# A change to a kernel

A Trainium2 kernel in Tile for eight cores. Each change is traced through the code before it is run; then its result is given, and at the end why.

## The inputs

From the reference program:

~~~python
D_MODEL = 2048
BATCH = 1
SEQ = 512
DEPTH = 1
HEAD_DIM = 64
N_HEADS_TOTAL = D_MODEL // HEAD_DIM
N_HEADS_A = N_HEADS_TOTAL // 4
N_KV_A = N_HEADS_A // 4
N_HEADS_B = N_HEADS_TOTAL // 4
N_HEADS_C = N_HEADS_TOTAL // 2
BLOCK = 128
WINDOW_A = 128
DILATED_PAIRS = ((128, 1), (512, 4), (2048, 16))
N_BUCKETS = 32
T5_MAX_DIST = 2048
D_FF = 256 * (-(-(8 * D_MODEL // 3) // 256))
CONV_WIDTH = 3
EPS = 1e-6
NEG_INF = -1e30
A_Q = N_HEADS_A * HEAD_DIM
A_KV = N_KV_A * HEAD_DIM
B_W = N_HEADS_B * HEAD_DIM
C_W = N_HEADS_C * HEAD_DIM
IN_WIDTH = A_Q + 2 * A_KV + 3 * B_W + 3 * C_W
MIX_WIDTH = A_Q + B_W + C_W
kernel_name = "hymba_style_swa_stickbreak_dilated_convffn"
_drawn_inputs = setup_float32
def setup_float32(seed: int = 0) -> dict:
    key = jax.random.key(0)
    ks = jax.random.split(key, 20)
    f32 = jnp.float32
    def nrm(k, shape, scale):
        return jax.random.normal(k, shape, f32) * scale
    return {
        "x": nrm(ks[0], (BATCH, SEQ, D_MODEL), 1.0),
        "attn_norm": 1.0 + nrm(ks[1], (DEPTH, D_MODEL), 0.02),
        "w_in": nrm(ks[2], (DEPTH, D_MODEL, IN_WIDTH), D_MODEL ** -0.5),
        "a_q_gain": 1.0 + nrm(ks[3], (DEPTH, HEAD_DIM), 0.02),
        "a_k_gain": 1.0 + nrm(ks[4], (DEPTH, HEAD_DIM), 0.02),
        "a_sinks": nrm(ks[5], (DEPTH, N_HEADS_A), 0.5),
        "c_q_gain": 1.0 + nrm(ks[6], (DEPTH, HEAD_DIM), 0.02),
        "c_k_gain": 1.0 + nrm(ks[7], (DEPTH, HEAD_DIM), 0.02),
        "rel_bias_table": nrm(ks[8], (N_BUCKETS, N_HEADS_A + N_HEADS_C), 0.5),
        "mix_out_gain": 1.0 + nrm(ks[9], (DEPTH, MIX_WIDTH), 0.02),
        "w_out": nrm(ks[10], (DEPTH, MIX_WIDTH, D_MODEL), MIX_WIDTH ** -0.5),
        "ffn_norm": 1.0 + nrm(ks[11], (DEPTH, D_MODEL), 0.02),
        "w_up": nrm(ks[12], (DEPTH, D_MODEL, 2 * D_FF), D_MODEL ** -0.5),
        "conv_w": nrm(ks[13], (DEPTH, CONV_WIDTH, 2 * D_FF), CONV_WIDTH ** -0.5),
        "conv_b": nrm(ks[14], (DEPTH, 2 * D_FF), 0.02),
        "w_down": nrm(ks[15], (DEPTH, D_FF, D_MODEL), D_FF ** -0.5),
    }
def setup_float32(seed=0):
    import zlib
    import numpy as np
    out = dict(_drawn_inputs(seed))
    spreads = {}
    factors = {'a_q_gain': 6.564,
     'a_k_gain': 8.0,
     'a_sinks': 57.318,
     'c_q_gain': 5.033,
     'c_k_gain': 5.436,
     'mix_out_gain': 3.636,
     'ffn_norm': 5.068,
     'conv_b': 5.098}
    for name, (base, spread) in spreads.items():
        noise = np.random.default_rng([zlib.crc32(name.encode()), seed]).standard_normal(out[name].shape)
        drawn = base * np.exp(spread * noise) if base else spread * noise
        out[name] = __import__('jax').numpy.asarray(drawn.astype(out[name].dtype))
    for name, factor in factors.items():
        out[name] = (out[name] * factor).astype(out[name].dtype)
    return out
def setup_inputs():
    return {k: jnp.asarray(v).astype(jnp.bfloat16) for k, v in setup_float32(0).items()}
~~~

## The kernel

This version passes the check below. Parts that the changes do not touch are left out, as marked.

~~~python
import math
import numpy as np
import ml_dtypes
import concourse.bass as bass
import concourse.tile as tile
from concourse import mybir
F32, BF, HF = mybir.dt.float32, mybir.dt.bfloat16, mybir.dt.float16
ACT = mybir.ActivationFunctionType
OP = mybir.AluOpType
GROUP = [list(range(8))]
EIGHT = ("core_a", "core_b", "hbm")
EPS = 1e-6
def input_shard_spec():
    return {
        "w_out": (None, None, EIGHT),
        "w_down": (None, None, EIGHT),
        "a_sinks": (None, EIGHT),
        "ffn_norm": (None, EIGHT),
    }
def _bucket(d):
    d = np.maximum(d, 0)
    large = 16 + (np.log(np.maximum(d, 1).astype(np.float32) / np.float32(16)) / np.float32(math.log(128.0))
                  * np.float32(16)).astype(np.int32)
    return np.where(d < 16, d, np.minimum(large, 31))
# ... lines 25 to 48 left out
def kernel(tc, ins, outs):
# ... lines 50 to 57 left out
    with ExitStack() as top, ExitStack() as whole:
        pool = lambda **kw: top.enter_context(tc.tile_pool(**kw))
        cons = pool(name="cons", bufs=1)
        psum = top.enter_context(tc.psum_pool(name="psum", bufs=1))
        work = pool(name="work", bufs=3)
        def bank(tag, bufs):
            def get(shape, dt=F32):
                return psum.tile(shape, dt, name="p" + tag, tag=tag, bufs=bufs)
            return get
        pa, pb, pc = bank("a", 2), bank("b", 3), bank("c", 3)
        E = mybir.EngineType
        manual = lambda: tc.manual_schedule(engines={E.PE, E.Activation, E.DVE, E.Pool})
        def behind(ins, first, cls=mybir.DependencyClass.Sync):
            tc.add_manual_dep(ins.ins, first.ins.name, mybir.DependencyInfo(cls, mybir.DependencyReason.DATA),
                              reason="order")
        long = pool(name="long", bufs=1)
        attp = tc.tile_pool(name="att", bufs=1, side="right")
        att = attp.__enter__()
        p1 = tc.tile_pool(name="p1", bufs=1)
# ... lines 77 to 79 left out
        def load(**kw):
            paced.append(nc.sync.dma_start(**kw))
            if len(paced) > 3:
                behind(paced[-1], paced[-4])
            return paced[-1]
        z0 = long.tile([128, 12288], BF, name="z0", tag="z")
        xn = [z0[:, t * 2048:(t + 1) * 2048] for t in range(4)]
        an = cons.tile([16, 128], BF, name="an")
        c16 = cons.tile([128, 768], HF, name="c16")
        cbf = cons.tile([128, 384], BF, name="cbf")
        oh = cons.tile([32, 640], BF, name="oh")
        lm = cons.tile([3, 640], F32, name="lm")
        const = lambda tl, a, nm: nc.sync.dma_start(out=tl, in_=nc.inline_tensor(a, nm)[:, :])
        const(cbf[:, 0:128], cbn[:, 0:128].copy(), "cbt")
        nc.sync.dma_start(out=an[:], in_=ins["attn_norm"][0].rearrange("(k p) -> k p", p=128))
# ... lines 95 to 98 left out
        def load_in(name, *segs, step=16):
            w = p1c.tile([128, 16, sum(n for _, n in segs)], BF, name=name)
            dst = 0
            for src, n in segs:
                for k in range(0, 16, step):
                    load(out=w[:, k:k + step, dst:dst + n], in_=wv[:, k:k + step, bass.ds(src, n)])
                dst += n
            return w
        const(oh[:], ohn, "oht")
        const(lm[:], lmn, "lmt")
        w_cq = load_in("w_cq", (2304 + pid * 128, 128), step=8)
        const(cbf[:, 128:384], cbn[:, 128:384].copy(), "cbu")
        const(c16[:], c16n, "c16t")
        w_ck = load_in("w_ck", (3328 + pid * 128, 128), step=8)
        w_abq = load_in("w_abq", (pid * 64, 64), (768 + pid * 64, 64))
        w_abk = load_in("w_abk", (512 + kv * 64, 64), (1280 + pid * 64, 64))
        w_v = load_in("w_v", (4352 + pid * 128, 128), (640 + kv * 64, 64), (1792 + pid * 64, 64))
        wo = att.tile([128, 16, 256], BF, name="wo")
        w_out = ins["w_out"][0]
# ... lines 118 to 120 left out
        xres = att.tile([128, 4, 256], BF, name="xres")
        load(out=xres[:], in_=x[:, bass.ds(pid * 256, 256)].rearrange("(t p) c -> p t c", p=128))
        wuv = w_up.rearrange("(k p) c -> p k c", p=128)
        def load_up(w, dst, src, n, step=4):
            return [load(out=w[:, k:k + step, dst:dst + n], in_=wuv[:, k:k + step, bass.ds(src + pid * 704, n)])
                    for k in range(0, 16, step)]
        wu1 = long.tile([128, 16, 640], BF, name="wu1")
        load_up(wu1, 0, 0, 384)
        load_up(wu1, 384, 5632, 256)
        wu2 = long.tile([128, 16, 768], BF, name="wu2", tag="z")
        load_up(wu2, 0, 384, 320)
        ident, tri, ones, strict, big, flip = (c16[:, i * 128:(i + 1) * 128] for i in range(6))
        tab = cons.tile([32, 3], BF, name="tab")
        sm = cons.tile([36, 128], BF, name="sm")
        sink = cons.tile([128, 1], BF, name="sink")
        sinkf = cons.tile([128, 1], F32, name="sinkf")
        cv = cons.tile([8, 768], BF, name="cv")
        c32 = cons.tile([128, 256], F32, name="c32")
        identb, blk, ind = cbf[:, 0:128], cbf[:, 128:256], cbf[:, 256:384]
        ident32, ones32 = c32[:, 0:128], c32[:, 128:256]
        epsc = cons.tile([128, 1], F32, name="epsc")
        mhalf = cons.tile([128, 12], F32, name="mhalf")
        gan = cons.tile([128, 16], BF, name="gan")
        strip = att.tile([128, 3, 512], F32, name="strip")
        vec = cons.tile([3, 640], F32, name="vec")
        vecd = dram.tile([3, 640], F32, name="vecd")
        col = cons.tile([128, 36], F32, name="col")
        qg = cons.tile([128, 2], F32, name="qg")
        colv = cons.tile([128, 6, 8], F32, name="colv")
        mixv = cons.tile([128, 4], F32, name="mixv")
        xT = p1c.tile([128, 16, 512], BF, name="xT")
        kC = att.tile([128, 512], HF, name="kC")
        qC = [att.tile([128, 512], HF, name=f"qC{h}") for h in range(2)]
        kAB = att.tile([128, 512], HF, name="kAB")
        qA = att.tile([128, 512], HF, name="qA")
        qB = att.tile([128, 512], HF, name="qB")
        nqB = att.tile([128, 512], HF, name="nqB")
        v = att.tile([128, 4, 2, 256], HF, name="v")
        gCt = [att.tile([128, 8, 130], F32, name=f"gC{h}") for h in range(2)]
        gC = [g[:].bitcast(BF) for g in gCt]
        gABt = [att.tile([128, 8, 132], F32, name=f"gAB{h}") for h in range(2)]
        gAB = [g[:].bitcast(BF) for g in gABt]
        payCt = [att.tile([128, 130], F32, name=f"payC{h}") for h in range(2)]
        payABt = [att.tile([128, 132], F32, name=f"payAB{h}") for h in range(2)]
        sq2 = [att.tile([128, 256], BF, name=f"sq2{h}") for h in range(4)]
        payXt = [long.tile([128, 129], F32, name=f"payX{t}") for t in range(4)]
        gXt = [long.tile([128, 2, 8, 129], F32, name=f"gX{h}") for h in range(2)]
        gX = [g[:].bitcast(BF) for g in gXt]
        x1 = long.tile([128, 4, 256], F32, name="x1")
        spare = gXt[1][:].rearrange("p a b c -> p (a b c)")
        junk = spare[:, 0:1024].bitcast(BF)
        sp = [[att.tile([128, 256], HF, name=f"sp{h}{j}") for j in range(4)] for h in range(2)]
        aB = [[att.tile([128, 256], HF, name=f"aB{h}{j}") for j in range(4)] for h in range(2)]
        with manual():
            nc.scalar.preload_act_table_set("natural_log_exp_and_others")
            nc.vector.memset(sm[:], 0.0)
            nc.vector.memset(epsc[:], EPS)
            nc.vector.memset(mhalf[:], -0.5)
            rb_t = ins["rel_bias_table"]
            with nc.allow_non_contiguous_dma("three columns"):
                nc.gpsimd.dma_start(out=tab[:, 0:1], in_=rb_t[:, bass.ds(pidg, 1)])
                nc.gpsimd.dma_start(out=tab[:, 1:3], in_=rb_t[:, bass.ds(8 + pidg * 2, 2)])
            for row, nm in ((32, "c_q_gain"), (33, "c_k_gain"), (34, "a_q_gain"), (35, "a_k_gain")):
                nc.gpsimd.dma_start(out=sm[row:row + 1, 0:64], in_=ins[nm][0:1, :])
            nc.gpsimd.dma_start(out=sm[0:2, :], in_=ins["ffn_norm"][0].rearrange("(k p) -> k p", p=128))
            mg = ins["mix_out_gain"]
            nc.gpsimd.dma_start(out=sm[2:3, :], in_=mg[0:1, bass.ds(1024 + pidg * 128, 128)])
            for h in range(2):
                nc.gpsimd.dma_start(out=sm[3:4, 64 * h:64 * h + 64], in_=mg[0:1, bass.ds(512 * h + pidg * 64, 64)])
            nc.gpsimd.dma_start(out=sink[:], in_=ins["a_sinks"][0:1, 0:1].broadcast_to([128, 1]))
            nc.gpsimd.memset(qC[0][64:128], 0.0)
            nc.gpsimd.memset(qC[1][0:64], 0.0)
# ... lines 193 to 199 left out
            def keep_warm(n, a):
                for i in range(n):
                    nc.tensor.matmul(warm[:], lhsT=a[:, 0:128], rhs=a[:, 0:512], start=True, stop=True)
            keep_warm(8, zero)
            ssq = cons.tile([128, 4, 3], F32, name="ssq")
            def square(t, act, i, a, b):
                if act:
                    nc.scalar.activation(junk[:, a:b], xn[t][:, a:b], ACT.Square, accum_out=ssq[:, t, i:i + 1])
                else:
                    nc.vector.tensor_tensor_reduce(junk[:, a:b], xn[t][:, a:b], xn[t][:, a:b], 1.0, 0.0,
                                                   OP.mult, OP.add, ssq[:, t, i:i + 1])
            def turn_x(t, k0, act):
                ps = (pc if act else pa)([128, 8, 128], BF)
                for k in range(8):
                    nc.tensor.transpose(ps[:, k, :], xn[t][:, (k0 + k) * 128:(k0 + k + 1) * 128], identb)
                dst = xT[:, k0:k0 + 8, t * 128:(t + 1) * 128]
                if act:
                    nc.scalar.activation(dst, ps[:], ACT.Copy)
                else:
                    nc.vector.tensor_copy(dst, ps[:])
            def gain(e, w, k0, k1, a=0, b=128):
                e.tensor_tensor(w[:, k0:k1, a:b].bitcast(HF), w[:, k0:k1, a:b],
                                gan[:, k0:k1].unsqueeze(2).broadcast_to([128, k1 - k0, b - a]), OP.mult)
            for t in range(4):
                turn_x(t, 0, False)
                turn_x(t, 8, True)
                if t == 0:
                    ps = pb([128, 16], BF)
                    nc.tensor.transpose(ps[:], an[:], identb[0:16, 0:16])
                    nc.vector.tensor_copy(gan[:], ps[:])
                keep_warm(2 if t < 3 else 7, xn[0])
                if t < 3:
                    square(t, True, 0, 0, 512)
                    square(t, False, 1, 512, 768)
            one2 = cons.tile([2, 128], BF, name="one2")
            nc.vector.memset(one2[:], 1.0)
# ... lines 236 to 238 left out
            nc.vector.memset(ssq[:, 3, 1:2], 0.0)
            gain(nc.vector, w_cq, 0, 8)
            gain(nc.vector, w_cq, 8, 16)
            for a, b in ((0, 512), (512, 640)):
                ps = pb([3, b - a])
# ... lines 244 to 246 left out
            nc.gpsimd.dma_start(out=vecd[:], in_=vec[:])
            square(3, False, 2, 0, 768)
            gain(nc.vector, w_ck, 0, 8)
            gain(nc.vector, w_ck, 8, 16)
            val = cons.tile([128, 4, 2], F32, name="val")
            vhl = cons.tile([128, 4, 2, 2], BF, name="vhl")
            rows2 = spare[0:2, 1536:2048].bitcast(BF).rearrange("p (a b) -> p a b", a=2)
            rbc = spare[:, 1024:1536]
            def row_norms():
                m = work.tile([128, 4], F32, name="m", tag="w0", bufs=12)
                nc.vector.tensor_reduce(m[:], ssq[:], mybir.AxisListType.X, OP.add)
                nc.vector.tensor_scalar(m[:], m[:], 1.0 / 2048, EPS, OP.mult, OP.add)
                nc.vector.tensor_scalar(val[:, :, 0], m[:], EPS, None, OP.mult)
                ln = work.tile([128, 4], F32, name="ln", tag="w0", bufs=12)
                nc.scalar.activation(ln[:], m[:], ACT.Ln)
                nc.scalar.activation(val[:, :, 1], ln[:], ACT.Exp, scale=-0.5)
                nc.vector.tensor_copy(vhl[:, :, :, 0], val[:])
                nc.vector.tensor_tensor(vhl[:, :, :, 1], val[:], vhl[:, :, :, 0], OP.subtract)
            def row_turn():
                for i in range(2):
                    ps = pb([2, 512])
                    for t in range(4):
                        nc.tensor.matmul(ps[:, t * 128:(t + 1) * 128], lhsT=vhl[:, t, i, :], rhs=identb, start=True, stop=True)
                    nc.scalar.activation(rows2[:, i, :], ps[:], ACT.Copy)
            def row_spread():
                ps = pb([128, 512])
                nc.tensor.matmul(ps[:], lhsT=one2[:], rhs=rows2[:, 1, :], start=True, stop=True)
                nc.scalar.activation(rbc, ps[:], ACT.Copy)
# ... lines 275 to 280 left out
            class Proj:
                def __init__(self, w, lo, n, bank=pa):
                    self.w, self.k, self.n, self.ts = w, 0, n, slice(lo, lo + n)
                    self.ps = bank([128, n])
                def run(self, n):
                    for k in range(self.k, self.k + n):
                        nc.tensor.matmul(self.ps[:], lhsT=self.w[:, k, :].bitcast(HF), rhs=xT[:, k, self.ts], start=(k == 0), stop=(k == 15))
                    self.k += n
                def square(self, rows):
                    self.sq = work.tile([128, 512], BF, name="sq", tag="w1", bufs=8)
                    nc.scalar.activation(self.sq[0:rows, 0:self.n], self.ps[0:rows], ACT.Square)
                def norm(self, dst, gain, rows, rev):
                    n = self.n
                    ms = pc([128, n])
                    nc.tensor.matmul(ms[0:rows], lhsT=blk[0:rows, 0:rows], rhs=self.sq[0:rows, 0:n], start=True, stop=False)
                    nc.tensor.matmul(ms[0:rows], lhsT=one2[:, 0:rows], rhs=rows2[:, 0, self.ts], start=False, stop=True)
                    rs = work.tile([128, 512], F32, name="rs", tag="w2", bufs=5)
                    nc.scalar.activation(rs[0:rows, 0:n], ms[0:rows], ACT.Ln)
                    nc.scalar.activation(rs[0:rows, 0:n], rs[0:rows, 0:n], ACT.Exp, scale=-0.5)
                    for d, a, b in dst:
                        f = (lambda t: t.rearrange("p (i q) -> p i q", q=128)) if rev else (lambda t: t)
                        o = f(d[:, self.ts])[:, :, ::-1] if rev else d[:, self.ts]
                        nc.vector.scalar_tensor_tensor(o, f(self.ps[a:b]), gain[a:b], f(rs[a:b, 0:n]), OP.mult, OP.mult)
            class Soft:
                def __init__(self, q, k, strip_h, i, lo, sinks):
                    self.n = n = (i + 1 - lo) * 128
                    self.lo, self.i, self.sinks = lo, i, sinks
                    self.strip_h = strip_h
                    s = self.s = pb([128, n])
                    nc.tensor.matmul(s[:], lhsT=q[:, i * 128:(i + 1) * 128], rhs=k[:, lo * 128:(i + 1) * 128],
                                     start=True, stop=True)
                def exps(self):
                    n, s, sinks, strip_h = self.n, self.s, self.sinks, self.strip_h
                    neg = work.tile([128, 512], F32, name="neg", tag="w2", bufs=5)
                    st = self.st = work.tile([128, 4], F32, name="st", tag="w0", bufs=12)
                    nc.vector.tensor_tensor_reduce(neg[:, 0:n], s[:], strip_h[:, 512 - n:512], 1.0, -3e38, OP.add, OP.max, st[:, 0:1])
                    if sinks:
                        nc.vector.tensor_scalar(st[:, 1:2], st[:, 0:1], sinkf[:], -1.0, OP.max, OP.mult)
                    else:
                        nc.vector.tensor_scalar(st[:, 1:2], st[:, 0:1], -1.0, None, OP.mult)
                    p = self.p = work.tile([128, 512], HF, name="p", tag="w3", bufs=4)
                    nc.scalar.activation(p[:, 0:n], neg[:, 0:n], ACT.Exp, bias=st[:, 1:2], accum_out=st[:, 2:3])
                    if sinks:
                        nc.scalar.activation(st[:, 3:4], sinkf[:], ACT.Exp, bias=st[:, 1:2])
                def scale(self):
                    st = self.st
                    if self.sinks:
                        nc.vector.tensor_tensor(st[:, 2:3], st[:, 2:3], st[:, 3:4], OP.add)
                    ri = work.tile([128, 1], F32, name="ri", tag="w0", bufs=12)
                    nc.vector.reciprocal(ri[:], st[:, 2:3])
                    fr = self.fr = work.tile([128, 128], HF, name="fr", tag="w1", bufs=8)
                    nc.vector.tensor_scalar(fr[:], flip, ri[:], None, OP.mult)
                def turn(self):
                    p, n, fr = self.p, self.n, self.fr
                    self.ps = pc([128, n])
                    for j in range(n // 128):
                        nc.tensor.matmul(self.ps[:, j * 128:(j + 1) * 128], lhsT=p[:, j * 128:(j + 1) * 128], rhs=fr[:],
                                         start=True, stop=True)
                def keep(self, act):
                    self.pt = att.tile([128, self.n], HF, name="pt", tag=f"pt{self.n}", bufs=4)
                    if act:
                        nc.scalar.activation(self.pt[:], self.ps[:], ACT.Copy)
                    else:
                        nc.vector.tensor_copy(self.pt[:], self.ps[:])
            class Values:
                def __init__(self, t):
                    self.t = t
                    self.ps = pa([128, 2, 2, 64])
                    for k in range(16):
                        nc.tensor.matmul(self.ps[:].rearrange("p a b c -> p (a b c)"), lhsT=xT[:, k, t * 128:(t + 1) * 128],
                                         rhs=w_v[:, k, :].bitcast(HF), start=(k == 0), stop=(k == 15))
                def keep(self):
                    r = val[:, self.t, 1:2]
                    nc.vector.tensor_scalar(v[:, self.t, :, 0:64], self.ps[:, :, 0, :], r, None, OP.mult)
                    nc.scalar.activation(v[:, self.t, :, 192:256], self.ps[:, :, 1, :], ACT.Copy, scale=r)
            def span(hh, j):
                return max(hh * 256, j * 128), hh * 256 + 256
            def stick_z(hh, j):
                a, b = span(hh, j)
                z = pc([128, b - a])
                nc.tensor.matmul(z[:], lhsT=kAB[:, j * 128:(j + 1) * 128], rhs=qB[:, a:b], start=True, stop=True)
                return z
            def stick_l(hh, j, z):
                a, b = span(hh, j)
                az = work.tile([128, 512], F32, name="az", tag="w2", bufs=5)
                nc.scalar.activation(az[:, 0:b - a], z[:], ACT.Abs)
                nc.scalar.activation(az[:, 0:b - a], az[:, 0:b - a], ACT.Exp, scale=-1.0)
                nc.scalar.activation(az[:, 0:b - a], az[:, 0:b - a], ACT.Ln, bias=1.0)
                return az
            def stick_sp(hh, j, z, az):
                a, b = span(hh, j)
                o = a - hh * 256
                nc.vector.scalar_tensor_tensor(sp[hh][j][:, o:256], z[:], 0.0, az[:, 0:b - a], OP.max, OP.add)
                if j >= 2 * hh:
                    nc.vector.tensor_tensor(sp[hh][j][:, o:o + 128], sp[hh][j][:, o:o + 128], strict, OP.mult)
            def stick_e(hh, j):
                a, b = span(hh, j)
                o = a - hh * 256
                e = pb([128, 256])
                nc.tensor.matmul(e[:, o:256], lhsT=kAB[:, j * 128:(j + 1) * 128], rhs=nqB[:, a:b], start=True, stop=False)
                if j >= 2 * hh:
                    nc.tensor.matmul(e[:, o:o + 128], lhsT=ident, rhs=big, start=False, stop=False)
                for jj in range(j + 1, 2 * hh + 2):
                    oo = span(hh, jj)[0] - hh * 256
                    nc.tensor.matmul(e[:, oo:256], lhsT=ones, rhs=sp[hh][jj][:, oo:256], start=False, stop=False)
                nc.tensor.matmul(e[:, o:256], lhsT=tri, rhs=sp[hh][j][:, o:256], start=False, stop=True)
                nc.scalar.activation(aB[hh][j][:, o:256], e[:, o:256], ACT.Exp, scale=-1.0)
            cq = Proj(w_cq, 0, 512)
            gain(nc.gpsimd, w_abk, 0, 16)
            gain(nc.gpsimd, w_v, 0, 16)
            nc.gpsimd.dma_start(out=cv[0:6, 0:704],
                                in_=ins["conv_w"][0].rearrange("i (h c) -> (i h) c", h=2)[:, bass.ds(pidg * 704, 704)])
            nc.gpsimd.dma_start(out=cv[6:8, 0:704],
                                in_=ins["conv_b"].rearrange("o (h c) -> (o h) c", h=2)[:, bass.ds(pidg * 704, 704)])
            nc.gpsimd.tensor_copy(cv[:, 704:768], cv[:, 640:704])
            cq.run(16)
            row_norms()
            cq.square(128)
            ck = Proj(w_ck, 0, 512)
            gain(nc.vector, w_abq, 0, 8)
            gain(nc.vector, w_abq, 8, 16)
            ck.run(6)
            row_turn()
            ck.run(6)
            ps = pb([128, 36], BF)
            nc.tensor.transpose(ps[:], sm[:], identb[0:36, 0:36])
# ... lines 407 to 409 left out
            cq.norm([(qC[0][0:64], 0, 64), (qC[1][64:128], 64, 128)], qg[:, 0:1], 128, True)
            ck.run(4)
            ck.square(128)
            HALF = [slice(0, 256), slice(256, 512)]
            def finish_q(p, hh):
                hs = HALF[hh]
                nc.vector.scalar_tensor_tensor(qB[64:128, hs], p.ps[64:128], 0.125, rbc[64:128, hs], OP.mult, OP.mult)
                p.square(64)
            def finish_k(p, hh):
                hs = HALF[hh]
                nc.vector.tensor_tensor(kAB[64:128, hs], p.ps[64:128], rbc[64:128, hs], OP.mult)
                p.square(64)
            norm_q = lambda p: p.norm([(qA[0:64], 0, 64)], qg[:, 1:2], 64, True)
            norm_k = lambda p: p.norm([(kAB[0:64], 0, 64)], col[:, 35:36], 64, False)
            minus = lambda hh: nc.gpsimd.tensor_scalar(nqB[64:128, HALF[hh]], qB[64:128, HALF[hh]], -1.0, None, OP.mult)
            abq = Proj(w_abq, 0, 256, pb)
            abq.run(6)
            ck.norm([(kC, 0, 128)], col[:, 33:34], 128, False)
            abq.run(10)
            finish_q(abq, 0)
        if True:
            abk = Proj(w_abk, 0, 256)
            gain(nc.vector, w_v, 0, 16, 128, 192)
            gain(nc.vector, w_v, 0, 16, 192, 256)
            start_c = lambda i, h: lambda: Soft(qC[h], kC, strip[:, 1 + h, :], i, 0, False)
            start_a = lambda i: lambda: Soft(qA, kAB, strip[:, 0, :], i, max(0, i - 1), True)
            soft, start = [], [f for hh in range(2) for f in
                               [start_c(i, h) for i in (2 * hh, 2 * hh + 1) for h in range(2)] + [start_a(2 * hh), start_a(2 * hh + 1)]]
            def begin(u):
                if u < 12:
                    soft.append(start[u]())
            zs, ls = {}, {}
            begin(0)
            abk.run(8)
            soft[0].exps()
            norm_q(abq)
            begin(1)
            minus(0)
            abk.run(8)
            soft[1].exps()
            begin(2)
            soft[0].scale()
            sticks = [[(0, 1), (0, 0)], [], [(1, 3)], [(1, 2)], [(1, 1)], [(1, 0)]]
            def step(u, fill, n=None, early=False, mid=None):
                soft[u].turn()
                if u + 2 < 12:
                    soft[u + 2].exps()
                if early:
                    fill()
                begin(u + 3)
                if u + 1 < 12:
                    soft[u + 1].scale()
                if mid:
                    mid()
                if n is not None:
                    stage = lambda m: sticks[m] if 0 <= m < 6 else []
                    for s in stage(n):
                        zs[s] = stick_z(*s)
                    for s in stage(n - 2):
                        stick_sp(*s, zs[s], ls[s])
                    for s in stage(n - 1):
                        ls[s] = stick_l(*s, zs[s])
                    for s in stage(n - 3):
                        stick_e(*s)
                if not early:
                    fill()
                soft[u].keep(u % 3 == 1)
            vals = []
            def value(t):
                vals.append(Values(t))
                if len(vals) > 1:
                    vals[-2].keep()
            finish_k(abk, 0)
            step(0, lambda: value(0))
            norm_k(abk)
            step(1, lambda: value(1), early=True)
            abq1 = Proj(w_abq, 256, 256)
            step(2, lambda: abq1.run(16), 0)
            finish_q(abq1, 1)
            minus(1)
            vals[-1].keep()
        def mix_c(hh):
            o = pa([128, 256])
            for i in (0, 1):
                for h in range(2):
                    for j in range(2 * hh + i + 1):
                        nc.tensor.matmul(o[:, i * 128:(i + 1) * 128], lhsT=v[:, j, 0, h * 128:(h + 1) * 128],
                                         rhs=soft[6 * hh + 2 * i + h].pt[:, j * 128:(j + 1) * 128], start=(h == 0 and j == 0),
                                         stop=(h == 1 and j == 2 * hh + i))
            return o
        def mix_ab(hh):
            o = pa([128, 256])
            for i in (0, 1):
                q = 2 * hh + i
                for j in range(q + 1):
                    nc.tensor.matmul(o[:, i * 128:(i + 1) * 128], lhsT=v[:, j, 1, 128:256],
                                     rhs=aB[hh][j][:, i * 128:(i + 1) * 128], start=(j == 0), stop=False)
                lo = max(0, q - 1)
                for j in range(lo, q + 1):
                    nc.tensor.matmul(o[:, i * 128:(i + 1) * 128], lhsT=v[:, j, 1, 0:128],
                                     rhs=soft[6 * hh + 4 + i].pt[:, (j - lo) * 128:(j - lo + 1) * 128], start=False, stop=(j == q))
            return o
        def mixed(o, pay, gain, sq):
            nc.scalar.activation(sq[:], o[:], ACT.Square)
            nc.vector.tensor_scalar(pay[:, 0:128].bitcast(BF), o[:], gain, None, OP.mult)
        def send(cc, n, dst, src, stats, sq, width):
            if stats:
                st = pb([128, 2, width])
                for t in range(2):
                    nc.tensor.matmul(st[:, t, :], lhsT=sq[:, t * 128:(t + 1) * 128],
                                     rhs=ind[:, 0:2] if width == 2 else ind[:, 2:3], start=True, stop=True)
                nc.scalar.activation(src[:, 128:128 + 2 * width], st[:].rearrange("p a b -> p (a b)"), ACT.Copy)
            inc = cc.remote_dma_broadcast_einops(dst[:], src[:], remote_sem=cc.sems[n], repeat="R p f -> S p R f")
            return inc, cc.last_trigger
        last_exp = []
        def token_scale(name, g, n, width, act):
            r = long.tile([128, n], F32, name=name)
            nc.vector.tensor_reduce(r[:], g.rearrange("p r f -> p f r"), mybir.AxisListType.X, OP.add)
            if act:
                nc.vector.tensor_scalar(r[:], r[:], 1.0 / width, None, OP.mult)
                nc.scalar.activation(r[:], r[:], ACT.Ln, bias=epsc[:])
                last_exp.append(nc.scalar.activation(r[:], r[:], ACT.Exp, scale=-0.5))
            else:
                nc.vector.tensor_scalar(r[:], r[:], 1.0 / width, EPS, OP.mult, OP.add)
                nc.gpsimd.tensor_tensor(r[:], r[:], mhalf[:, 0:n], OP.pow)
            return r
        class Out:
            def __init__(self, hh):
                self.hh = hh
                self.pc, self.pab = {}, {}
            def rc(self, act):
                self.rC = token_scale(f"rC{self.hh}", gCt[self.hh][:, :, 128:130], 2, 1024, act)
            def rab(self, act):
                self.rAB = token_scale(f"rAB{self.hh}", gABt[self.hh][:, :, 128:132], 4, 512, act)
            def c_mm(self, t, bank):
                hh = self.hh
                ps = self.pc[t] = bank([128, 256])
                for k in range(8):
                    nc.tensor.matmul(ps[:], lhsT=gC[hh][:, k, t * 128:(t + 1) * 128], rhs=wo[:, k, :], start=(k == 0), stop=(k == 7))
            def c_add(self, t):
                i = 2 * self.hh + t
                nc.vector.scalar_tensor_tensor(x1[:, i, :], self.pc[t][:], self.rC[:, t:t + 1], xres[:, i, :], OP.mult, OP.add)
            def ab_mm(self, t, *banks):
                hh = self.hh
                ps = self.pab[t] = [bank([128, 256]) for bank in banks]
                for k in range(8):
                    for b in range(2):
                        nc.tensor.matmul(ps[b][:], lhsT=gAB[hh][64 * b:64 * b + 64, k, t * 128:(t + 1) * 128],
                                         rhs=wo[64 * b:64 * b + 64, 8 + k, :], start=(k == 0), stop=(k == 7))
            def ab_add(self, t):
                xt = x1[:, 2 * self.hh + t, :]
                for b in range(2):
                    nc.vector.scalar_tensor_tensor(xt, self.pab[t][b][:], self.rAB[:, 2 * t + b:2 * t + b + 1], xt, OP.mult, OP.add)
                jk = work.tile([128, 256], BF, name="jk", tag="w1", bufs=8)
                nc.scalar.activation(jk[:], xt, ACT.Square, accum_out=payXt[2 * self.hh + t][:, 128:129])
            def turn(self, cc, n, t):
                hh = self.hh
                pay = payXt[2 * hh + t]
                ps = pb([128, 2, 128])
                for h in range(2):
                    nc.tensor.transpose(ps[:, h, :], x1[:, 2 * hh + t, h * 128:(h + 1) * 128], ident32)
                nc.vector.tensor_scalar(pay[:, 0:64].bitcast(BF), ps[:, 0, :], col[:, 0:1], None, OP.mult)
                nc.scalar.activation(pay[:, 64:128].bitcast(BF), ps[:, 1, :], ACT.Copy, scale=col[:, 1:2])
                dst = gXt[hh][:, t]
                inc = cc.remote_dma_broadcast_einops(dst, pay[:], remote_sem=cc.sems[n], repeat="R p f -> S p R f")
                cc.wait_inc(cc.sems[n], inc, acquire=[dst])
                return cc.last_trigger
        outp = [Out(0), Out(1)]
        gate_w = lambda t: (lambda k: wu1[:, k, t * 128:(t + 1) * 128]) if t < 3 else \
            (lambda k: wu2[:, k, (t - 3) * 128:(t - 2) * 128])
        up_w = lambda t: (lambda k: wu1[:, k, 384 + t * 128:512 + t * 128]) if t < 2 else \
            (lambda k: wu2[:, k, 384 + (t - 2) * 128:512 + (t - 2) * 128])
        tiles = [f for t in range(5) for f in ((gate_w(t), lambda i, t=t: colv[:, t, 2 * i:2 * i + 1]),
                                               (up_w(t), lambda i, t=t: colv[:, t, 2 * i + 1:2 * i + 2]))]
        tiles.append((lambda k: wu2[:, k, 256:384], lambda i: mixv[:, i:i + 1]))
        turns = [0]
        def up(hh, m):
            turns[0] += 1
            ps = (pa if turns[0] % 5 < 2 else pb)([128, 256])
            for k in range(16):
                nc.tensor.matmul(ps[:].rearrange("p (t q) -> p t q", t=2), lhsT=tiles[m][0](k), rhs=gX[hh][:, :, k // 2, (k % 2) * 128:(k % 2) * 128 + 128],
                                 start=(k == 0), stop=(k == 15))
            return ps
        def row_scale(hh, act, part=3, r=None):
            if part & 1:
                r = token_scale(f"r2{hh}", gXt[hh][:, :, :, 128].rearrange("p t r -> p r t"), 2, 2048, act)
            if part == 1:
                return r
            ps = pc([128, 256])
            for t in range(2):
                dg = work.tile([128, 128], F32, name="dg", tag="w1", bufs=8)
                nc.vector.tensor_scalar(dg[:], ident32, r[:, t:t + 1], None, OP.mult)
                nc.tensor.matmul(ps[:, t * 128:(t + 1) * 128], lhsT=ones32, rhs=dg[:], start=True, stop=True)
            nc.vector.tensor_copy(r2b[:, hh * 256:hh * 256 + 256], ps[:])
        def conv_a(hh, m, ps):
            tap = tiles[m][1]
            o = 4 + hh * 256
            nc.vector.tensor_tensor(U[:, m, o:o + 256], ps[:], r2b[:, o - 4:o + 252], OP.mult)
            c = work.tile([128, 256], BF, name="c", tag="w1", bufs=8)
            nc.scalar.activation(c[:], U[:, m, o:o + 256], ACT.Identity, bias=tap(3), scale=tap(2))
            return c
        def conv_b(hh, m, c):
            tap = tiles[m][1]
            o = 4 + hh * 256
            nc.vector.scalar_tensor_tensor(c[:], U[:, m, o - 1:o + 255], tap(1), c[:], OP.mult, OP.add)
            nc.vector.scalar_tensor_tensor(c[:], U[:, m, o - 2:o + 254], tap(0), c[:], OP.mult, OP.add)
            return c
        def conv(hh, m, ps):
            return conv_b(hh, m, conv_a(hh, m, ps))
        gates = {}
        def act_piece(cc, n0, hh, m, c):
            t = m // 2
            if m % 2 == 0 and m < 10:
                s = gates[hh] = work.tile([128, 256], BF, name="s", tag="w1", bufs=8)
                nc.scalar.activation(s[:], c[:], ACT.Silu)
                return
            if m < 10:
                a = work.tile([128, 256], BF, name="a", tag="w1", bufs=8)
                nc.vector.tensor_tensor(a[:], gates[hh][:], c[:], OP.mult)
            else:
                s = work.tile([128, 256], BF, name="s", tag="w1", bufs=8)
                nc.scalar.activation(s[64:128], c[0:64], ACT.Silu)
                a = work.tile([128, 128], BF, name="a5", tag="w1", bufs=8)
                for b in range(2):
                    nc.vector.tensor_tensor(a[64 * b:64 * b + 64], s[64:128, b * 128:b * 128 + 128],
                                            c[64:128, b * 128:b * 128 + 128], OP.mult)
            g = gact[hh][t]
            inc = cc.remote_dma_broadcast_einops(g[:], a[:], remote_sem=cc.sems[n0 + t], repeat="R p f -> S p R f")
            cc.wait_inc(cc.sems[n0 + t], inc, acquire=[g[:]])
        with tc.collective(replica_groups=GROUP, shared_outs=[g[0][:] for g in (gCt, gABt, gXt)] + [g[1][:] for g in (gCt, gABt)],
                           sems=6) as cc:
            def exchange(n, g, *a):
                inc, trig = send(cc, n, g, *a)
                cc.wait_inc(cc.sems[n], inc, acquire=[g[:]])
                return trig
            abk1 = Proj(w_abk, 256, 256)
            step(3, lambda: abk1.run(16), 1)
            norm_q(abq1)
            finish_k(abk1, 1)
            norm_k(abk1)
            o_c = mix_c(0)
            mixed(o_c, payCt[0], col[:, 2:3], sq2[0])
            step(4, lambda: None, 2)
            exchange(0, gCt[0], payCt[0], True, sq2[0], 1)
            step(5, lambda: value(2), 3)
            o_ab = mix_ab(0)
            mixed(o_ab, payABt[0], col[:, 3:4], sq2[1])
            step(6, lambda: value(3), 4)
            vals[-1].keep()
            trig = exchange(1, gABt[0], payABt[0], True, sq2[1], 2)
            ps = pb([128, 6, 8], BF)
            for t in range(6):
                nc.tensor.transpose(ps[:, t, :], cv[:, t * 128:(t + 1) * 128], identb[0:8, 0:8])
            nc.vector.tensor_copy(colv[:], ps[:])
            nc.gpsimd.tensor_copy(mixv[0:64], colv[0:64, 5, 0:8:2])
            nc.gpsimd.tensor_copy(mixv[64:128], colv[64:128, 5, 1:8:2])
            p1.__exit__(None, None, None)
            late = pool(name="late", bufs=1)
            gact = [[late.tile([128, 8, 256 if t < 5 else 128], BF, name=f"gact0{t}", tag=f"ga{t}") for t in range(6)]]
            U = late.tile([128, 11, 516], BF, name="U")
            r2b = late.tile([128, 512], F32, name="r2b")
            whole.enter_context(manual())
            if True:
                outp[0].rc(True)
                outp[0].c_mm(0, pb)
                outp[0].c_mm(1, pb)
                outp[0].c_add(0)
                outp[0].c_add(1)
                def mid():
                    outp[0].rab(True)
                    outp[0].ab_mm(0, pb, pa)
                    outp[0].ab_mm(1, pb, pa)
                    outp[0].ab_add(0)
                    outp[0].ab_add(1)
                    outp[0].turn(cc, 2, 0)
                    trigs.append(outp[0].turn(cc, 5, 1))
                trigs = []
                step(7, lambda: None, 5, mid=mid)
                trigX = trigs[0]
                step(8, lambda: None, 6)
                step(9, lambda: None, 7)
                step(10, lambda: None, 8)
                nc.gpsimd.memset(U[:, :, 0:4], 0.0)
                o_c = mix_c(1)
                mixed(o_c, payCt[1], col[:, 2:3], sq2[2])
                exchange(3, gCt[1], payCt[1], True, sq2[2], 1)
                r20 = row_scale(0, True, 1)
                ps = up(0, 0)
                row_scale(0, True, 2, r20)
                step(11, lambda: None)
                o_ab = mix_ab(1)
                mixed(o_ab, payABt[1], col[:, 3:4], sq2[3])
                exchange(4, gABt[1], payABt[1], True, sq2[3], 2)
                nxt = up(0, 1)
                behind(nc.scalar.preload_act_table_set("silu_and_others"), last_exp[-1])
                act_piece(None, 0, 0, 0, conv(0, 0, ps))
                ps = nxt
            for l in load_up(wu2, 384, 5632 + 256, 384) + load_up(wu2, 320, 5632 + 640, 64, step=16):
                behind(l, trigX)
        with tc.collective(replica_groups=GROUP, shared_outs=[gXt[1][:]] + [g[:] for g in gact[0]], sems=8) as cc:
            o1 = outp[1]
            for m in range(1, 11):
                nxt = up(0, m + 1) if m < 10 else None
                c = conv_a(0, m, ps)
                if m == 1:
                    o1.rc(False)
                    o1.rab(False)
                    o1.c_mm(0, pc)
                    o1.c_mm(1, pc)
                if m == 2:
                    o1.c_add(0)
                    o1.c_add(1)
                    o1.ab_mm(0, pc, pc)
                if m == 3:
# ... lines 724 to 729 left out
                if m == 7:
                    r21 = row_scale(1, False, 1)
                if m == 9:
                    row_scale(1, False, 2, r21)
                act_piece(cc, 2, 0, m, conv_b(0, m, c))
                ps = nxt
        attp.__exit__(None, None, None)
        ffn = pool(name="ffn", bufs=1, side="right")
        gact.append([ffn.tile([128, 8, 256 if t < 5 else 128], BF, name=f"gact1{t}") for t in range(6)])
        wd = ffn.tile([128, 8, 6, 256], BF, name="wd")
        wdv = ins["w_down"][0].rearrange("(r q) c -> r q c", r=8)
        loads = []
        for r in range(8):
            loads.append(nc.sync.dma_start(out=wd[:, r, 0:5, :], in_=wdv[r, 0:640, :].rearrange("(t p) c -> p t c", p=128)))
        for b in (0, 64):
            loads.append(nc.sync.dma_start(out=wd[b:b + 64, :, 5, :], in_=wdv[:, 640:704, :].rearrange("r p c -> p r c")))
        behind(loads[0], trigX)
        for i in range(2, len(loads)):
            behind(loads[i], loads[i - 2])
        fin = ffn.tile([128, 4, 256], BF, name="fin")
        gfin = [ffn.tile([128, 8, 256], BF, name=f"gfin{t}") for t in range(2)]
        with tc.collective(replica_groups=GROUP, shared_outs=[g[:] for g in gact[1] + gfin], sems=8) as cc:
            if True:
                ps = up(1, 0)
                for m in range(11):
                    nxt = up(1, m + 1) if m < 10 else None
                    act_piece(cc, 0, 1, m, conv(1, m, ps))
                    ps = nxt
                def down(hh, fin_sems):
                    pd = [pc([128, 256]) for _ in range(2)]
                    for r in range(8):
                        for t in range(2):
                            nc.tensor.matmul(pd[t][:], lhsT=gact[hh][5][64 * t:64 * t + 64, r, :],
                                             rhs=wd[64 * t:64 * t + 64, r, 5, :], start=(r == 0), stop=False)
                    for t in range(2):
                        for tt in range(5):
                            for r in range(8):
                                nc.tensor.matmul(pd[t][:], lhsT=gact[hh][tt][:, r, t * 128:(t + 1) * 128], rhs=wd[:, r, tt, :],
                                                 start=False, stop=(tt == 4 and r == 7))
                        ti = 2 * hh + t
                        nc.vector.tensor_tensor(fin[:, ti, :], pd[t][:], x1[:, ti, :], OP.add)
                        yield ti
                def gather(cc, n, ti):
                    inc = cc.remote_dma_broadcast_einops(gfin[ti][:], fin[:, ti, :], remote_sem=cc.sems[n], repeat="R p f -> S p R f")
                    cc.wait_inc(cc.sems[n], inc, acquire=[gfin[ti][:]])
                    nc.sync.dma_start(out=out[0, ti * 128:(ti + 1) * 128, :], in_=gfin[ti][:].rearrange("p a b -> p (a b)"))
                for ti in down(0, 6):
                    gather(cc, 6 + ti, ti)
        gfin += [late.tile([128, 8, 256], BF, name=f"gfin{t}", tag=f"ga{t}") for t in (2, 3)]
        with tc.collective(replica_groups=GROUP, shared_outs=[g[:] for g in gfin[2:]], sems=2) as cc:
            if True:
                for ti in down(1, 0):
                    gather(cc, ti - 2, ti)
~~~

## The check

Each version is built for the chip and then run in the instruction-level simulator with its race detector on. The run must end, and the outputs must be finite and agree with the reference within bounds. A version can fail by a data race, a semaphore race, a deadlock, NaN or inf, wrong values, a read of memory that it has not written, or a refusal by the build. The simulator fills memory that was never written with NaN and refuses most reads of bytes that still belong to an earlier tile. Tile gives a tile its slot at its first write; tiles of one tag take their slots in the order in which the code first writes them, while other ready work may be reordered; a deadlock over slots is found when the kernel is built. The race detector takes semaphore waits and drains, with what follows from them, as order. Queue order serves between TensorE's matmuls and transposes, except in the row-tile case below; on another engine it does not order a compute instruction's write after an earlier compute instruction's read, whatever the distance. It also counts as data races, when nothing orders them, two engines on one PSUM bank and 32-partition quadrant, reads included; two matmuls from different row tiles of one tiling mode into one bank and quadrant; and two Pool instructions in which different Q7 cores both read or both write the same 16 partitions, the cores being counted from each operand's start partition. A wait on an engine's compute instruction covers its earlier compute instructions. Most reads of SBUF or PSUM bytes last written under another tensor's name are refused, padding included.

## Change 1, to the kernel above

~~~diff
--- before.py
+++ after.py
@@ -171,7 +171,8 @@
         junk = spare[:, 0:1024].bitcast(BF)
         sp = [[att.tile([128, 256], HF, name=f"sp{h}{j}") for j in range(4)] for h in range(2)]
         aB = [[att.tile([128, 256], HF, name=f"aB{h}{j}") for j in range(4)] for h in range(2)]
-        with manual():
+        whole.enter_context(manual())
+        if True:
             nc.scalar.preload_act_table_set("natural_log_exp_and_others")
             nc.vector.memset(sm[:], 0.0)
             nc.vector.memset(epsc[:], EPS)
@@ -429,8 +430,6 @@
             finish_q(abq, 0)
         if True:
             abk = Proj(w_abk, 0, 256)
-            gain(nc.vector, w_v, 0, 16, 128, 192)
-            gain(nc.vector, w_v, 0, 16, 192, 256)
             start_c = lambda i, h: lambda: Soft(qC[h], kC, strip[:, 1 + h, :], i, 0, False)
             start_a = lambda i: lambda: Soft(qA, kAB, strip[:, 0, :], i, max(0, i - 1), True)
             soft, start = [], [f for hh in range(2) for f in
@@ -439,30 +438,18 @@
                 if u < 12:
                     soft.append(start[u]())
             zs, ls = {}, {}
-            begin(0)
-            abk.run(8)
-            soft[0].exps()
-            norm_q(abq)
-            begin(1)
-            minus(0)
-            abk.run(8)
-            soft[1].exps()
-            begin(2)
-            soft[0].scale()
-            sticks = [[(0, 1), (0, 0)], [], [(1, 3)], [(1, 2)], [(1, 1)], [(1, 0)]]
-            def step(u, fill, n=None, early=False, mid=None):
+            sticks = [[(1, 3), (1, 2)], [(1, 1)], [(1, 0)]]
+            def step(u, fill=None, n=None, mid=None):
                 soft[u].turn()
                 if u + 2 < 12:
                     soft[u + 2].exps()
-                if early:
-                    fill()
                 begin(u + 3)
                 if u + 1 < 12:
                     soft[u + 1].scale()
                 if mid:
                     mid()
                 if n is not None:
-                    stage = lambda m: sticks[m] if 0 <= m < 6 else []
+                    stage = lambda m: sticks[m] if 0 <= m < 3 else []
                     for s in stage(n):
                         zs[s] = stick_z(*s)
                     for s in stage(n - 2):
@@ -471,23 +458,45 @@
                         ls[s] = stick_l(*s, zs[s])
                     for s in stage(n - 3):
                         stick_e(*s)
-                if not early:
+                if fill:
                     fill()
                 soft[u].keep(u % 3 == 1)
-            vals = []
-            def value(t):
-                vals.append(Values(t))
-                if len(vals) > 1:
-                    vals[-2].keep()
+            begin(0)
+            begin(1)
+            abk.run(8)
+            soft[0].exps()
+            norm_q(abq)
+            abk.run(8)
+            soft[1].exps()
+            begin(2)
+            minus(0)
+            soft[0].scale()
             finish_k(abk, 0)
-            step(0, lambda: value(0))
+            abq1 = Proj(w_abq, 256, 256)
+            abq1.run(8)
             norm_k(abk)
-            step(1, lambda: value(1), early=True)
-            abq1 = Proj(w_abq, 256, 256)
-            step(2, lambda: abq1.run(16), 0)
+            for j in (1, 0):
+                zs[j] = stick_z(0, j)
+            for j in (1, 0):
+                ls[j] = stick_l(0, j, zs[j])
+            step(0, lambda: abq1.run(8))
+            gain(nc.vector, w_v, 0, 16, 128, 192)
+            gain(nc.vector, w_v, 0, 16, 192, 256)
+            step(1)
+            for j in (1, 0):
+                stick_sp(0, j, zs[j], ls[j])
+            vals = [Values(0)]
             finish_q(abq1, 1)
+            step(2)
             minus(1)
-            vals[-1].keep()
+            norm_q(abq1)
+            vals[0].keep()
+            for j in (1, 0):
+                stick_e(0, j)
+            vals.append(Values(1))
+            step(3)
+            vals[1].keep()
+            abk1 = Proj(w_abk, 256, 256)
         def mix_c(hh):
             o = pa([128, 256])
             for i in (0, 1):
@@ -642,21 +651,17 @@
                 inc, trig = send(cc, n, g, *a)
                 cc.wait_inc(cc.sems[n], inc, acquire=[g[:]])
                 return trig
-            abk1 = Proj(w_abk, 256, 256)
-            step(3, lambda: abk1.run(16), 1)
-            norm_q(abq1)
-            finish_k(abk1, 1)
-            norm_k(abk1)
             o_c = mix_c(0)
             mixed(o_c, payCt[0], col[:, 2:3], sq2[0])
-            step(4, lambda: None, 2)
+            step(4, lambda: abk1.run(8))
             exchange(0, gCt[0], payCt[0], True, sq2[0], 1)
-            step(5, lambda: value(2), 3)
+            step(5, lambda: abk1.run(8))
             o_ab = mix_ab(0)
             mixed(o_ab, payABt[0], col[:, 3:4], sq2[1])
-            step(6, lambda: value(3), 4)
-            vals[-1].keep()
+            finish_k(abk1, 1)
+            vals.append(Values(2))
             trig = exchange(1, gABt[0], payABt[0], True, sq2[1], 2)
+            norm_k(abk1)
             ps = pb([128, 6, 8], BF)
             for t in range(6):
                 nc.tensor.transpose(ps[:, t, :], cv[:, t * 128:(t + 1) * 128], identb[0:8, 0:8])
@@ -668,12 +673,15 @@
             gact = [[late.tile([128, 8, 256 if t < 5 else 128], BF, name=f"gact0{t}", tag=f"ga{t}") for t in range(6)]]
             U = late.tile([128, 11, 516], BF, name="U")
             r2b = late.tile([128, 512], F32, name="r2b")
-            whole.enter_context(manual())
             if True:
+                step(6, lambda: vals.append(Values(3)), 0)
+                vals[2].keep()
                 outp[0].rc(True)
                 outp[0].c_mm(0, pb)
+                outp[0].c_add(0)
+                step(7, None, 1)
+                vals[3].keep()
                 outp[0].c_mm(1, pb)
-                outp[0].c_add(0)
                 outp[0].c_add(1)
                 def mid():
                     outp[0].rab(True)
@@ -684,11 +692,10 @@
                     outp[0].turn(cc, 2, 0)
                     trigs.append(outp[0].turn(cc, 5, 1))
                 trigs = []
-                step(7, lambda: None, 5, mid=mid)
+                step(8, None, 2, mid=mid)
                 trigX = trigs[0]
-                step(8, lambda: None, 6)
-                step(9, lambda: None, 7)
-                step(10, lambda: None, 8)
+                step(9, None, 3)
+                step(10, None, 4)
                 nc.gpsimd.memset(U[:, :, 0:4], 0.0)
                 o_c = mix_c(1)
                 mixed(o_c, payCt[1], col[:, 2:3], sq2[2])
@@ -696,7 +703,7 @@
                 r20 = row_scale(0, True, 1)
                 ps = up(0, 0)
                 row_scale(0, True, 2, r20)
-                step(11, lambda: None)
+                step(11, None, 5)
                 o_ab = mix_ab(1)
                 mixed(o_ab, payABt[1], col[:, 3:4], sq2[3])
                 exchange(4, gABt[1], payABt[1], True, sq2[3], 2)
~~~

### Trace

1. The hunks, in order.
- Hunk 1: the first `with manual():` becomes `whole.enter_context(manual())`, so PE, Activation, DVE and Pool keep written order from here on.
- Hunk 2: the two DVE gains of `w_v`, columns 128–192 and 192–256, leave this place.
- Hunk 3: `sticks` shrinks to three stages for hh=1; `step` loses `early`, and `fill` becomes optional.
- Hunk 4: the hh=0 stick work is written out by hand. `abq1`, `Values(0)`, `Values(1)` and the gains move; `abk1` is created early. Tags a, b and c.
- Hunk 5: `abk1` runs in steps 4 and 5; `finish_k`, `Values(2)` and `norm_k` follow.
- Hunk 6: the later `manual()` goes; step 6 with `Values(3)`, and step 7, move behind `p1.__exit__`.
- Hunk 7: `mid` moves from step 7 to step 8; stage numbers become 2, 3, 4.
- Hunk 8: step 11 gets stage 5.

2. Gains. Does a matmul read `w_v` before it is scaled? The Pool gain of columns 0–128 precedes these hunks. The two DVE gains stand before `step(1)`, and `vals = [Values(0)]` comes after it. All 256 columns are therefore rewritten as fp16 before the first `w_v[:, k, :].bitcast(HF)`, and Tile's tracked dependencies put semaphores on that edge.

3. Operands of the hh=0 sticks. `stick_z(0, j)` reads all 128 rows of `kAB` and `qB`, columns 0–255. `finish_q(abq, 0)` and `finish_k(abk, 0)` give rows 64–127; `norm_k(abk)` gives `kAB[0:64]`. The fill of `qB[0:64]` is in an unseen stretch that the change does not edit. `minus(0)` precedes `stick_e(0, j)`. Keys are integers for hh=0 and tuples for hh=1, so nothing collides in `zs`.

4. Tag a, two slots. Written order of first writes is cq, ck, abk, abq1, Values(0), Values(1), mix_c(0), abk1, mix_ab(0), Values(2), Values(3). `abk1` takes its slot only at its first matmul in step 4, after `mix_c(0)`. Values(0) needs abk's slot, whose last reader `norm_k(abk)` is earlier. Values(1) needs abq1's slot, and `norm_q(abq1)` is earlier. mix_c(0) and abk1 follow `vals[0].keep()` and `vals[1].keep()`. At Values(2), abk1 is still live because `norm_k(abk1)` comes later, but mix_ab(0) has been read by `mixed`, so a slot can be free. Values(3) comes after `norm_k(abk1)`. With slots taken from the free ones, tag a advances.

5. Tag b, three slots. At `begin(1)` the live tiles are abq, s0 and s1. `begin(2)` follows `soft[0].exps()`, which reads s0 for the last time. Later begins follow the `exps` of the unit before, and each `stick_e` tile is freed by its own Exp. Units 10 and 11 begin in steps 7 and 8, after `norm_q(abq1)` and `norm_k(abk1)` have filled the second halves. No tile is starved here.

6. Tag c, three slots, first half. z(0,1) and z(0,0) stay live until their `stick_sp`, which is after step 1. Steps 0 and 1 each add one `turn` tile: two plus one makes three. `soft[0].keep` frees the third before turn(1) can need it. Then the two `stick_sp` calls free both z tiles ahead of step 2. This half fits.

7. Tag c, second half, by step.
- Step 6, n=0: turn(6), z(1,3), z(1,2), three live; `keep(6)` then frees one. `stage(-2)` is empty, so no `stick_sp` runs.
- Step 7, n=1: turn(7) takes the third slot. z(1,1) then needs a slot while turn(7), z(1,3) and z(1,2) are live. Can it get one? `keep(7)` is on ACT, since 7 % 3 == 1, behind `stick_l(1,3)` and `stick_l(1,2)`, which read finished tiles. ACT reaches it without z(1,1), so turn(7) is released and z(1,1) enters. `stage(n - 2)` = `stage(-1)` is still empty.
- At the end of step 7 the live tiles are z(1,3), z(1,2) and z(1,1): all three slots. Each is read again by `stick_sp`, so the Abs in `stick_l` does not release it.

8. Step 8, n=2, `mid=mid`. The first line is `soft[u].turn()`, whose `self.ps = pc([128, n])` needs a tag c slot for its first matmul. None is free. The earliest release is `stick_sp(1, 3)`, on DVE, under `for s in stage(n - 2)` in the same step. Does DVE reach it without turn(8)? DVE order in step 8 is the reduce of `exps(10)`, `scale(9)`, `mid()`, then `stick_sp(1, 3)`. exps(10) reads s10, begun in step 7, and scale(9) reads sums already made; both can run. Inside `mid`, `outp[0].ab_add(0)` reads `self.pab[t][b]`, which `outp[0].ab_mm(0, pb, pa)` writes on PE. In PE order those matmuls come after turn(8). So turn(8) waits for `stick_sp(1, 3)` to release z(1,3); that instruction stands behind `ab_add(0)`; that needs `ab_mm(0)`; and that stands behind turn(8). The circle is closed.

9. Can anything break it? All four compute engines are under `manual()`, and `whole` has not ended, so neither DVE nor PE may move ahead. ACT's only read of z is the Abs, and it is not the last reader. Pool reads no PSUM. In the old version the stages were spread: after its step 6 (n=4) `stick_sp(1, 3)` had run and only z(1,2) and z(1,1) were live, so turn(7) found a third slot before `mid`. Pairing (1,3) with (1,2) and starting at n=0 in step 6 raises that count from two to three.

10. Remaining places. `Values(3)` reads `xT` and `w_v` after `p1.__exit__` and after `late` is opened. If `p1c` is that pool (its binding is left out), the late tiles share its bytes. Their printed first writes, the memset of `U` among them, come after Values(3), and a slot is given at first write; how the builder treats access after the pool closes is not shown. `stick_e(1, 0)` in step 11 precedes `mix_ab(1)`, and all four hh=1 blocks get z, l, sp and e once.

11. Weighing. The slot cycle over tag c at turn(8) follows from printed lines and fixed engine order, on every schedule, and would be found at build. The late read of `p1c` tiles is only a possible fault, resting on an unseen line. Forecast: a deadlock over the three `pc` slots.

Verdict before the run: it deadlocks (chance of passing: 5 in 100).

### Result

The version deadlocked.

~~~text
concourse.bass_interp.DeadlockException: Deadlock detected!
Tile pc_950 (needed by I-951, InstMatmult from kernel.py::338) is waiting for a slot of tag 'c' of pool 'psum' (bufs=3); all of that tag's slots are held by pc_870, pc_872, pc_926.
If the tiles on a line above must be live at the same time, raise bufs= for their tag or give some of them another tag.
Core 0, ins I-952, InstMatmult from kernel.py::338 deadlocked waiting for instruction I-951, InstMatmult from kernel.py::338 to start in instruction I-952
Core 0, ins I-953, InstMatmult from kernel.py::338 deadlocked waiting for instruction I-951, InstMatmult from kernel.py::338 to start in instruction I-953
Core 0, ins I-963, InstMatmult from kernel.py::311 deadlocked waiting for instruction I-954, InstMatmult from kernel.py::338 to start in instruction I-963
Core 0, ins I-975, InstMatmult from kernel.py::566 deadlocked waiting for instruction I-963, InstMatmult from kernel.py::311 to start in instruction I-975
Core 0, ins I-976, InstMatmult from kernel.py::566 deadlocked waiting for instruction I-975, InstMatmult from kernel.py::566 to start in instruction I-976
Core 0, ins I-977, InstMatmult from kernel.py::566 deadlocked waiting for instruction I-976, InstMatmult from kernels/tile_own_a
~~~

## Trying a fix

Steps 7 and 8 found it: pc_950 is turn(8)'s tile, first written by I-951; holders pc_870, pc_872, pc_926 are z(1,3), z(1,2), z(1,1); I-963 is begin(11), I-975 mid's first ab_mm. Stick_sp must precede turn(8). Step 10's late reads, likely of p1, also move.

~~~diff
--- before.py
+++ after.py
@@ -453,8 +453,7 @@
                     for s in stage(n):
                         zs[s] = stick_z(*s)
-                    for s in stage(n - 2):
-                        stick_sp(*s, zs[s], ls[s])
                     for s in stage(n - 1):
                         ls[s] = stick_l(*s, zs[s])
+                        stick_sp(*s, zs[s], ls[s])
                     for s in stage(n - 3):
                         stick_e(*s)
@@ -669,4 +668,5 @@
             nc.gpsimd.tensor_copy(mixv[0:64], colv[0:64, 5, 0:8:2])
             nc.gpsimd.tensor_copy(mixv[64:128], colv[64:128, 5, 1:8:2])
+            step(6, lambda: vals.append(Values(3)), 0)
             p1.__exit__(None, None, None)
             late = pool(name="late", bufs=1)
@@ -675,5 +675,4 @@
             r2b = late.tile([128, 512], F32, name="r2b")
             if True:
-                step(6, lambda: vals.append(Values(3)), 0)
                 vals[2].keep()
                 outp[0].rc(True)
~~~

In step 7 stick_sp frees z(1,3) and z(1,2) before mid, so turn(8) meets only z(1,1), and z(1,0) takes the third slot. z(1,1) itself waits for keep(7) or a stick_sp, neither of which needs it. Stages 3 to 5 add no z tile. Step 6 before the pool exit leaves engine order as it was. A fault in the newly fixed order that the deadlock hid, a race among them, is the remaining risk. Chance of passing: 82 in 100.

The patched version passed the check.

The pass confirms that the patch cures the deadlock over tag c for the check; the patched version was not run on a chip. "Stick_sp must precede turn(8)" is too strict: standing ahead of `mid()` on DVE would do. What is given up is the stage between `stick_l` and `stick_sp`, so DVE can wait for ACT's Ln. Moving step 6 ahead of the pool exit guesses at the left-out `p1c` binding and, untested alone, is not proven necessary.

## Why change 1 failed

A PSUM slot is held until its tile's last access, read or write, and under `manual()` each compute engine keeps written order. When all slots of a tag are held and an instruction waits for one, at least one release must therefore be reachable without that instruction or a later one of its queue. The rule comes from the code and the terms of the check. Before the change, single-block stages for hh=1 left at most two z tiles live at each `turn`, so turn(7), ahead of `mid`, found a slot.

On a chip. The build stops while the instructions are being ordered, so no program exists and nothing reaches a chip.

The trace in hindsight. Steps 7 and 8 decided it, and the holders in the message agree with their count.

Step 1 is false in "and step 7, move behind `p1.__exit__`": step 7 already stood behind it before the change. What crossed is step 6 with `Values(3)`, and the `keep` calls of `vals[2]` and `vals[3]`.

The doubt of step 10, `Values(3)` reading `xT` and `w_v` after the pool closes, rested on the unprinted binding of `p1c`. The patched version puts step 6 ahead of the exit, so its pass leaves that doubt unanswered. Step 3's fill of `qB[0:64]` also rested on left-out lines.

To carry over. When pipeline stages are merged or shifted under a fixed engine order, count a tag's live tiles at each new first write. Where all slots are held, check that at least one instruction releasing a slot does not stand behind work that needs the blocked instruction or a later one of its queue.
